# A change to a kernel

A Trainium2 kernel in Tile. Each change is traced through the code before it is run; then its result is given, and at the end why.

## The inputs

From the reference program:

~~~python
D_MODEL = 1024
BATCH = 1
SEQ = 512
DEPTH = 1
GRID_W = 64
NA_HEADS = 8
NA_HEAD_DIM = 64
NA_WIDTH = NA_HEADS * NA_HEAD_DIM
NA_WIN_ROWS_MAX = 8
NA_WIN_COLS = 16
MLA_HEADS = 8
MLA_Q_LORA = 256
MLA_KV_LORA = 128
MLA_NOPE_DIM = 64
MLA_ROPE_DIM = 32
MLA_QK_DIM = MLA_NOPE_DIM + MLA_ROPE_DIM
MLA_V_DIM = 64
MLA_WIDTH = MLA_HEADS * MLA_V_DIM
MLA_Q_BLOCK = 128
ROPE_THETA = 10000.0
IN_SIZES = (NA_WIDTH, NA_WIDTH, NA_WIDTH, MLA_Q_LORA, MLA_KV_LORA, MLA_ROPE_DIM, D_MODEL, D_MODEL)
IN_TOTAL = 3 * NA_WIDTH + MLA_Q_LORA + MLA_KV_LORA + MLA_ROPE_DIM + 2 * D_MODEL
FFN_HIDDEN = -(-8 * D_MODEL // (3 * 256)) * 256
DN_ALPHA = (2.0 * DEPTH) ** 0.25
DN_BETA = (8.0 * DEPTH) ** -0.25
LN_EPS = 1e-5
RMS_EPS = 1e-6
kernel_name = "hybrid_na2d_mla_gated_deepnorm_encoder"
_first_inputs = setup_inputs
_narrow_inputs = setup_inputs
~~~

The reference program's inputs, by name, type and shape:

~~~text
x: float32 [1, 512, 1024]
w_in: float32 [1, 1024, 4000]
b_gate: float32 [1, 2048]
na_rpb: float32 [1, 8, 15, 31]
mla_q_norm: float32 [1, 256]
mla_w_uq: float32 [1, 256, 768]
mla_kv_norm: float32 [1, 128]
mla_w_ukv: float32 [1, 128, 1024]
w_branch_na: float32 [1, 512, 1024]
w_branch_mla: float32 [1, 512, 1024]
w_out: float32 [1, 1024, 1024]
ln1_g: float32 [1, 1024]
ln1_b: float32 [1, 1024]
w_ffn_in: float32 [1, 1024, 5632]
w_ffn_out: float32 [1, 2816, 1024]
ln2_g: float32 [1, 1024]
ln2_b: float32 [1, 1024]
~~~

## The kernel

This version passes the check below.

~~~python
from contextlib import ExitStack
import concourse.bass as bass
import concourse.tile as tile
from concourse import mybir
from concourse._compat import with_exitstack
from concourse.masks import make_identity
F32 = mybir.dt.float32
F32R = mybir.dt.float32r
BF16 = mybir.dt.bfloat16
AF = mybir.ActivationFunctionType
ALU = mybir.AluOpType
AX = mybir.AxisListType
PSUM = bass.MemoryType.PSUM
P = 128
D = 1024
T = 512
KC = D // P
NTB = T // P
H = 8
HD = 64
QK = 96
LAT = 416
FF = 2816
NJ = FF // P
GRID_W = 64
ROWS = T // GRID_W
WIN_C = 16
ALPHA = 2.0 ** 0.25
LN_EPS = 1e-5
RMS_EPS = 1e-6
NA_SCALE = HD ** -0.5
MLA_SCALE = QK ** -0.5
MASKED = -1.0e30
WARM = 8
MLA_STEPS = (4, 1)
NA_PARTS = (
    ((1, 0, 128, 0), (0, 0, 256, 0)),
    ((1, 0, 192, 448), (0, 64, 256, 512)),
    ((1, 0, 192, 192), (0, 64, 256, 256)),
    ((1, 0, 256, 640), (0, 128, 256, 768)),
)
NA_STEPS = (4, 2, 6)
@with_exitstack
def encoder_block(
    ctx: ExitStack,
    tc: tile.TileContext,
    xT, xr, wlat, wv, wqk, wgb, wga, bgate, nabias, rope, gcols, lcols,
    wuq, wukv, wbr_b, wbr_a, wout, ln1, wfi, wfo, ln2, out,
):
    nc = tc.nc
    act, dve, pool, pe = nc.scalar, nc.vector, nc.gpsimd, nc.tensor
    cst = ctx.enter_context(tc.tile_pool(name="cst", bufs=1))
    sb = ctx.enter_context(tc.tile_pool(name="sb", bufs=1))
    ps = ctx.enter_context(tc.tile_pool(name="ps", bufs=1, space=PSUM))
    serial = [0]
    BUFS = dict(raw=2, hi=2, lo=2, X=8, QK=12, V=6, PT=10, SP=6, OT=10, G=8, M=3, Q=4, B=2, u=2, s=24, t=3)
    PBUFS = dict(A=3, S=2, T=2, V=1)
    def st(tag, shape, dt=F32):
        serial[0] += 1
        return sb.tile(shape, dt, tag=tag, name=f"{tag}{serial[0]}", bufs=BUFS[tag])
    def pt(tag):
        serial[0] += 1
        return ps.tile([P, 512], F32, tag="ps" + tag, name=f"ps{tag}{serial[0]}", bufs=PBUFS[tag])
    def f(ap):
        return ap.bitcast(F32)
    def split(raw, hi, lo):
        act.activation(hi, raw, AF.Copy)
        dve.tensor_tensor(out=lo, in0=raw, in1=f(hi), op=ALU.subtract)
    class Weights:
        def __init__(self, src, cols=D, step=512, tags=("raw", "hi", "lo")):
            raw = st(tags[0], [P, cols])
            nc.sync.dma_start(out=raw, in_=src)
            self.step, self.parts = step, []
            whole = tags[1] == "hi" and (st("hi", [P, cols], F32R), st("lo", [P, cols], F32R))
            for c in range(0, cols, step):
                if whole:
                    hi, lo = [t[:, c:c + step] for t in whole]
                else:
                    hi = st(tags[1], [P, step], F32R)
                    lo = st(tags[2], [P, step], F32R)
                split(raw[:, c:c + step], hi, lo)
                self.parts.append((hi, lo))
        def __call__(self, c0, n):
            hi, lo = self.parts[c0 // self.step]
            c0 %= self.step
            return hi[:, c0:c0 + n], lo[:, c0:c0 + n]
    def mm3(o, a, b, first, last, go_on=False):
        (ah, al), (bh, bl) = a, b
        pe.matmul(o, lhsT=ah, rhs=bh, start=first, stop=False, skip_group_check=go_on)
        pe.matmul(o, lhsT=ah, rhs=bl, start=False, stop=False, skip_group_check=go_on)
        pe.matmul(o, lhsT=al, rhs=bh, start=False, stop=last, skip_group_check=go_on)
    zeros = st("M", [P, 512], BF16)
    dve.memset(zeros, 0.0)
    idle = pt("T")
    for i in range(WARM):
        pe.matmul(idle, lhsT=zeros[:, :P], rhs=zeros, start=True, stop=True)
    ident = cst.tile([P, P], F32, name="ident")
    make_identity(nc, ident)
    swap = cst.tile([P, P], F32, name="swap")
    pool.tensor_copy(swap[:, 0:64], ident[:, 64:128])
    pool.tensor_copy(swap[:, 64:128], ident[:, 0:64])
    half_neg = cst.tile([P, 1], F32, name="half_neg")
    pool.memset(half_neg, -0.5)
    inv_n = cst.tile([P, 2], F32, name="inv_n")
    pool.memset(inv_n[:, 0:1], 1.0 / 256)
    pool.memset(inv_n[:, 1:2], 1.0 / 128)
    def rsqrt_eps(src, eps, n=1):
        v = st("s", [P, n])
        pool.tensor_scalar(out=v, in0=src, scalar1=1.0, scalar2=eps, op0=ALU.mult, op1=ALU.add)
        o = st("s", [P, n])
        pool.tensor_tensor(out=o, in0=v, in1=half_neg.broadcast_to([P, n]), op=ALU.pow)
        return o
    xs = []
    latp = [pt(t) for t in ("A", "A", "A", "V")]
    for c in range(KC // 2):
        xraw = st("V", [P, 2, T])
        wraw = st("raw", [P, 2, LAT])
        if c == 0:
            for k in range(2):
                nc.sync.dma_start(out=wraw[:, k, :], in_=wlat[c][:, k, :])
                for t_ in (slice(0, 256), slice(256, 512)) if k == 0 else (slice(0, 512),):
                    nc.sync.dma_start(out=xraw[:, k, t_], in_=xT[c][:, k, t_])
        else:
            nc.sync.dma_start(out=xraw, in_=xT[c])
            nc.sync.dma_start(out=wraw, in_=wlat[c])
        xh = st("X", [P, 2, T], F32R)
        xl = st("X", [P, 2, T], F32R)
        xs.append((xh, xl))
        whs = st("hi", [P, 2, LAT], F32R)
        wls = st("lo", [P, 2, LAT], F32R)
        for k in range(2):
            wh, wl = whs[:, k, :], wls[:, k, :]
            split(wraw[:, k, :], wh, wl)
            for t_ in (slice(0, 256), slice(256, 512)) if c == 0 and k == 0 else (slice(0, 512),):
                split(xraw[:, k, t_], xh[:, k, t_], xl[:, k, t_])
            for tb in range(NTB):
                t_ = slice(tb * P, tb * P + P)
                mm3(latp[tb][:, :LAT], (xh[:, k, t_], xl[:, k, t_]), (wh, wl),
                    c == 0 and k == 0, c == KC // 2 - 1 and k == 1)
    def xk(kc, t_=slice(0, T)):
        h_, l_ = xs[kc // 2]
        return h_[:, kc % 2, t_], l_[:, kc % 2, t_]
    rope_sb = cst.tile([P, 2, NTB, 16], F32, name="rope_sb")
    nc.sync.dma_start(out=rope_sb, in_=rope)
    gc = cst.tile([P, 3], F32, name="gc")
    nc.sync.dma_start(out=gc, in_=gcols)
    bg = cst.tile([P, 16], F32, name="bg")
    nc.sync.dma_start(out=bg, in_=bgate)
    lc = cst.tile([P, 2, KC], F32, name="lc")
    nc.sync.dma_start(out=lc, in_=lcols)
    bgh = cst.tile([P, 16], F32, name="bgh")
    pool.tensor_scalar(out=bgh, in0=bg, scalar1=0.5, scalar2=0.0, op0=ALU.mult, op1=ALU.add)
    def evac_split(psv, hi, lo, scale=1.0):
        act.activation(hi, psv, AF.Copy if isinstance(scale, float) else AF.Identity, scale=scale)
        dve.scalar_tensor_tensor(out=lo, in0=psv, scalar=scale, in1=f(hi), op0=ALU.mult, op1=ALU.subtract)
    def transposed(tag, width, src):
        o = pt(tag)
        for tb in range(NTB):
            pe.transpose(o[:width, tb * P:tb * P + P], src(tb), ident)
        return o
    def evac_v(o, v):
        pv = o.rearrange("p (g b d) -> p g b d", g=4, b=2)
        vv = v.rearrange("p (g b d) -> p g b d", g=4, b=4)
        act.activation(vv[:, :, 0::3, :], pv, AF.Copy)
        dve.tensor_tensor(out=vv[:, :, 1:3, :], in0=pv, in1=f(vv[:, :, 0::3, :]), op=ALU.subtract)
    def values(vs, tag, stat, nk, mov):
        for tp in range(2):
            o = pt(tag)
            for i in range(2):
                tb = tp * 2 + i
                for kc in range(nk):
                    mm3(o[:, i * 256:i * 256 + 256], stat(kc, slice(tb * P, tb * P + P)), mov(kc),
                        kc == 0, kc == nk - 1)
                    if kc % 2 == 1:
                        yield
            v = st("V", [P, 1024], F32R)
            evac_v(o, v)
            vs.append(v)
    def vstat(vs, kc, hh):
        return vs[kc // 2][:, (kc % 2) * 512 + hh * P:(kc % 2) * 512 + hh * P + P]
    def values_na(half, tag):
        ws = [Weights(wv[half, i], D, 512, ("raw", "hi", "lo") if (half, i) != (0, 1) else ("Q", "OT", "OT"))
              for i in range(2)]
        yield from values(vna[half], tag, xk, KC, lambda kc: ws[kc // 4]((kc % 4) * 256, 256))
    def values_mla(half):
        vmla[half] = []
        for _ in values(vmla[half], "A", lambda kc, t_: (ckv[0][:, t_], ckv[1][:, t_]), 1,
                        lambda kc: (uv[0][:, half * 256:half * 256 + 256], uv[1][:, half * 256:half * 256 + 256])):
            pass
    def proj_x(src, o):
        w = Weights(src)
        for kc in range(KC):
            mm3(o, w(kc * P, P), xk(kc), kc == 0, kc == KC - 1)
            yield
    gates = []
    ga = {}
    def gate_b(fc):
        o = pt("A")
        yield from proj_x(wgb[fc], o)
        g = st("G", [P, T])
        act.activation(g, o, AF.Tanh, bias=bgh[:, 8 + fc:9 + fc], scale=0.5)
        gates.append(g)
    def gate_a(fc, tag):
        o = pt("A")
        yield from proj_x(wga[fc], o)
        g = st(tag, [P, T])
        act.activation(g, o, AF.Tanh, bias=bgh[:, fc:fc + 1], scale=0.5)
        ga[fc] = g
    def branch(w, fc, ot, o):
        for kc in range(4):
            mm3(o, w(kc * 256 + (fc % 2) * P, P), ot[kc], kc == 0, kc == 3)
            yield
    def branch_b(pair):
        w = Weights(wbr_b[pair])
        for fc in (2 * pair, 2 * pair + 1):
            o = pt("A")
            yield from branch(w, fc, oB, o)
            dve.scalar_tensor_tensor(out=gates[fc], in0=gates[fc], scalar=1.0, in1=o, op0=ALU.add, op1=ALU.mult)
    filler = []
    def pump(n):
        while n > 0 and filler:
            try:
                next(filler[0])
                n -= 1
            except StopIteration:
                filler.pop(0)
    def drain(gen):
        while any(g is gen for g in filler):
            pump(1)
    vna = [[], []]
    filler.append(values_na(0, "S"))
    pump(2)
    uk = (st("u", [P, 512], F32R), st("u", [P, 512], F32R))
    uv = (st("B", [P, 512], F32R), st("B", [P, 512], F32R))
    uqw = [Weights(wuq[c], 768, 384, ("Q", "PT", "PT")) for c in range(2)]
    ukv_raw = st("Q", [P, 512])
    nc.sync.dma_start(out=ukv_raw, in_=wukv[:, 0:512])
    split(ukv_raw, *uk)
    ukv_raw = st("Q", [P, 512])
    nc.sync.dma_start(out=ukv_raw, in_=wukv[:, 512:1024])
    split(ukv_raw, *uv)
    kr = cst.tile([P, NTB, 32], F32, name="kr")
    latn = []
    for tb in range(NTB):
        ss = st("s", [P, 2])
        junk = st("M", [P, 384])
        act.activation(junk[:, :256], latp[tb][:, 0:256], AF.Square, accum_out=ss[:, 0:1])
        act.activation(junk[:, 256:384], latp[tb][:, 256:384], AF.Square, accum_out=ss[:, 1:2])
        act.activation(kr[:, tb, :], latp[tb][:, 384:416], AF.Copy)
        ms = st("s", [P, 2])
        pool.tensor_tensor(out=ms, in0=ss, in1=inv_n, op=ALU.mult)
        rs = rsqrt_eps(ms, RMS_EPS, 2)
        ln = st("SP", [P, 384])
        dve.tensor_scalar(out=ln[:, 0:256], in0=latp[tb][:, 0:256], scalar1=rs[:, 0:1], scalar2=None, op0=ALU.mult)
        dve.tensor_scalar(out=ln[:, 256:384], in0=latp[tb][:, 256:384], scalar1=rs[:, 1:2], scalar2=None, op0=ALU.mult)
        latn.append(ln)
    kro = cst.tile([P, NTB, 32], F32, name="kro")
    cos, sin = rope_sb[:, 0], rope_sb[:, 1]
    kts = st("M", [P, 4, NTB, 16])
    kt = [kts[:, i] for i in range(4)]
    pool.tensor_tensor(out=kt[0], in0=kr[:, :, 0:16], in1=cos, op=ALU.mult)
    pool.tensor_tensor(out=kt[1], in0=kr[:, :, 16:32], in1=sin, op=ALU.mult)
    pool.tensor_tensor(out=kro[:, :, 0:16], in0=kt[0], in1=kt[1], op=ALU.subtract)
    pool.tensor_tensor(out=kt[2], in0=kr[:, :, 16:32], in1=cos, op=ALU.mult)
    pool.tensor_tensor(out=kt[3], in0=kr[:, :, 0:16], in1=sin, op=ALU.mult)
    pool.tensor_tensor(out=kro[:, :, 16:32], in0=kt[2], in1=kt[3], op=ALU.add)
    pump(100)
    filler.append(gate_b(0))
    latT = []
    for c in range(3):
        o = transposed("T", P, lambda tb: latn[tb][:, c * P:c * P + P])
        hi = st("OT", [P, T], F32R)
        lo = st("OT", [P, T], F32R)
        evac_split(o, hi, lo, gc[:, c:c + 1])
        latT.append((hi, lo))
    ckv = latT[2]
    pump(4)
    q_sb = []
    for tb in range(NTB):
        t_ = slice(tb * P, tb * P + P)
        banks = []
        for half in range(2):
            o = pt("A")
            for c in range(2):
                mm3(o[:, :384], (latT[c][0][:, t_], latT[c][1][:, t_]), uqw[c](half * 384, 384), c == 0, c == 1)
            banks.append(o)
        q = st("Q", [P, H, QK])
        act.activation(q[:, 0:6, 0:64], banks[0][:, :384].rearrange("p (h d) -> p h d", h=6), AF.Copy)
        act.activation(q[:, 6:8, 0:64], banks[1][:, :128].rearrange("p (h d) -> p h d", h=2), AF.Copy)
        h0 = banks[1][:, 128:256].rearrange("p (h d) -> p h d", h=H)
        h1 = banks[1][:, 256:384].rearrange("p (h d) -> p h d", h=H)
        cb = rope_sb[:, 0, tb:tb + 1, :].broadcast_to([P, H, 16])
        sbb = rope_sb[:, 1, tb:tb + 1, :].broadcast_to([P, H, 16])
        tmp = st("M", [P, 4, H, 16])
        dve.tensor_tensor(out=tmp[:, 0], in0=h0, in1=cb, op=ALU.mult)
        dve.tensor_tensor(out=tmp[:, 1], in0=h1, in1=sbb, op=ALU.mult)
        dve.tensor_tensor(out=tmp[:, 2], in0=h1, in1=cb, op=ALU.mult)
        dve.tensor_tensor(out=tmp[:, 3], in0=h0, in1=sbb, op=ALU.mult)
        pool.tensor_tensor(out=q[:, :, 64:80], in0=tmp[:, 0], in1=tmp[:, 1], op=ALU.subtract)
        pool.tensor_tensor(out=q[:, :, 80:96], in0=tmp[:, 2], in1=tmp[:, 3], op=ALU.add)
        q_sb.append(q)
    krT = transposed("T", 32, lambda tb: kro[:, tb, :])
    ksets = []
    for i in range(4):
        kh = st("QK", [QK, T], F32R)
        kl = st("QK", [QK, T], F32R)
        if i == 0:
            evac_split(krT[:32, :], kh[64:96, :], kl[64:96, :])
        else:
            act.activation(kh[64:96, :], krT[:32, :], AF.Copy)
            act.activation(kl[64:96, :], f(ksets[0][1][64:96, :]), AF.Copy)
        ksets.append((kh, kl))
    opairs = {}
    def finish_pv(o, name, h, outs):
        if h % 2 == 0:
            opairs[name] = st("M", [P, T])
        opair = opairs[name]
        main = slice(0, 64) if h % 2 == 0 else slice(64, 128)
        rest = slice(64, 128) if h % 2 == 0 else slice(0, 64)
        tmp = st("M", [P, T])
        act.activation(tmp[main, :], o[rest, :], AF.Copy)
        dve.tensor_tensor(out=opair[main, :], in0=o[main, :], in1=tmp[main, :], op=ALU.add)
        if h % 2 == 1:
            hi = st("OT", [P, T], F32R)
            lo = st("OT", [P, T], F32R)
            split(opair, hi, lo)
            outs.append((hi, lo))
    oB = []
    vmla = {}
    qts = {}
    accs = {}
    def mla_keys(pair):
        o = pt("A")
        c_ = slice(pair * P, pair * P + P)
        mm3(o, (uk[0][:, c_], uk[1][:, c_]), ckv, True, True)
        for e in range(2):
            kh, kl = ksets[(2 * pair + e) % 4]
            evac_split(o[e * 64:e * 64 + 64, :], kh[0:64, :], kl[0:64, :])
    def mla_queries(h):
        qT = transposed("T", QK, lambda tb: q_sb[tb][:, h, :])
        qh = st("QK", [QK, T], F32R)
        ql = st("QK", [QK, T], F32R)
        evac_split(qT[:QK, :], qh, ql, MLA_SCALE)
        qts[h] = (qh, ql)
    def mla_scores(h, half):
        kh, kl = ksets[h % 4]
        qh, ql = qts[h]
        probs = []
        for qb in (2 * half, 2 * half + 1):
            t_ = slice(qb * P, qb * P + P)
            s = pt("S")
            mm3(s, (qh[:, t_], ql[:, t_]), (kh, kl), True, True)
            mx = st("s", [P, 1])
            dve.reduce_max(out=mx, in_=s, axis=AX.X, negate=True)
            pr = st("SP", [P, 512])
            sm = st("s", [P, 1])
            act.activation(pr[:, :512], s, AF.Exp, bias=mx, accum_out=sm)
            rc = st("s", [P, 1])
            dve.reciprocal(out=rc, in_=sm)
            pool.tensor_scalar(out=pr[:, :512], in0=pr[:, :512], scalar1=rc, scalar2=0.0, op0=ALU.mult, op1=ALU.add)
            probs.append(pr)
        return probs
    def mla_apply(h, half, probs, steps):
        pts = []
        for kp in range(2):
            o = pt("T")
            for k in range(2):
                for qb in range(2):
                    kc = 2 * kp + k
                    pe.transpose(o[:, k * 256 + qb * P:k * 256 + qb * P + P], probs[qb][:, kc * P:kc * P + P], ident)
            ph = st("PT", [P, T], F32R)
            pl = st("PT", [P, T], F32R)
            evac_split(o, ph, pl)
            pts.append((ph, pl))
        pump(steps[0])
        if half == 0:
            accs[h] = pt("V")
        o = accs[h][:, half * 256:half * 256 + 256]
        for kc in range(NTB):
            v = vstat(vmla[h // 4], kc, h % 4)
            c_ = slice((kc % 2) * 256, (kc % 2) * 256 + 256)
            pe.matmul(o, lhsT=v, rhs=pts[kc // 2][0][:, c_], start=kc == 0, stop=False)
            pe.matmul(o, lhsT=v, rhs=pts[kc // 2][1][:, c_], start=False, stop=kc == NTB - 1)
        if half == 1:
            finish_pv(accs[h], "B", h, oB)
        pump(steps[1])
    oA = []
    qk = {}
    def na_qk(p):
        qo = pt("A")
        yield from proj_x(wqk[2 * p], qo)
        ko = pt("A")
        yield from proj_x(wqk[2 * p + 1], ko)
        for e in range(2):
            m_ = slice(e * 64, e * 64 + 64)
            r_ = slice(64 - e * 64, 128 - e * 64)
            q = st("QK", [P, T], F32R)
            act.activation(q[m_, :], qo[m_, :], AF.Copy, scale=NA_SCALE)
            dve.scalar_tensor_tensor(out=q[r_, :], in0=qo[m_, :], scalar=NA_SCALE, in1=f(q[m_, :]),
                                     op0=ALU.mult, op1=ALU.subtract)
            kh = st("QK", [P, T], F32R)
            act.activation(kh[m_, :], ko[m_, :], AF.Copy)
            act.activation(kh[r_, :], ko[m_, :], AF.Copy)
            kl = st("QK", [P, T], F32R)
            dve.tensor_tensor(out=kl[m_, :], in0=ko[m_, :], in1=f(kh[m_, :]), op=ALU.subtract)
            act.activation(kl[r_, :], f(kl[m_, :]), AF.Copy)
            qk[2 * p + e] = (q, kh, kl)
    def na_scores(h):
        q, kh, kl = qk[h]
        bias = st("B", [P, 3, 256])
        nc.sync.dma_start(out=bias, in_=nabias[h])
        pr = st("Q", [P, 7 * P])
        pool.memset(pr[0:64, 128:192], 0.0)
        pool.memset(pr[0:64, 384:448], 0.0)
        pool.memset(pr[64:128, 448:512], 0.0)
        pool.memset(pr[64:128, 704:768], 0.0)
        for half in range(2):
            s = pt("S")
            for i in range(2):
                b = half * 2 + i
                k0 = (0, 64, 192, 256)[b]
                t_ = slice(b * P, b * P + P)
                so = s[:, i * 256:i * 256 + 256]
                pe.matmul(so, lhsT=q[:, t_], rhs=kh[:, k0:k0 + 256], start=True, stop=False)
                pe.matmul(so, lhsT=q[:, t_], rhs=kl[:, k0:k0 + 256], start=False, stop=True)
            e = st("SP", [P, 512])
            ev = e.rearrange("p (a b) -> p a b", a=2)
            dve.tensor_tensor(out=ev, in0=s.rearrange("p (a b) -> p a b", a=2),
                              in1=bias[:, half:half + 2, :], op=ALU.add)
            mx = st("s", [P, 2])
            dve.reduce_max(out=mx, in_=ev, axis=AX.X, negate=True)
            sm = st("s", [P, 2])
            for i in range(2):
                act.activation(ev[:, i, :], ev[:, i, :], AF.Exp, bias=mx[:, i:i + 1], accum_out=sm[:, i:i + 1])
            rc = st("s", [P, 2])
            dve.reciprocal(out=rc, in_=sm)
            for i in range(2):
                b = half * 2 + i
                for lo, c0, c1, dst in NA_PARTS[b]:
                    m_ = slice(0, 64) if lo else slice(64, 128)
                    pool.tensor_scalar(out=pr[m_, dst:dst + c1 - c0], in0=ev[m_, i, c0:c1], scalar1=rc[m_, i:i + 1],
                                       scalar2=0.0, op0=ALU.mult, op1=ALU.add)
        return pr
    def na_apply(h, pr, steps):
        o = pt("T")
        for i, c in enumerate((0, 3, 6)):
            pe.transpose(o[:, i * P:i * P + P], pr[:, c * P:c * P + P], ident)
        oh = st("PT", [P, 384], F32R)
        ol = st("PT", [P, 384], F32R)
        evac_split(o[:, :384], oh, ol)
        pump(steps[2])
        o = pt("T")
        pe.transpose(o[:, 64:192], pr[:, 4 * P:5 * P], ident)
        pe.transpose(o[:, 320:448], pr[:, 2 * P:3 * P], ident)
        pe.transpose(o[:, 0:384].rearrange("p (a b) -> p a b", a=2)[:, :, 0:64], pr[:, P:2 * P], swap)
        pe.transpose(o[:, 128:512].rearrange("p (a b) -> p a b", a=2)[:, :, 128:192], pr[:, 5 * P:6 * P], swap)
        ih = st("PT", [P, T], F32R)
        il = st("PT", [P, T], F32R)
        evac_split(o, ih, il)
        pump(steps[0])
        o = pt("V")
        plan = [(0, oh, ol, 0, 0, 192), (3, oh, ol, 192, 320, 192), (1, ih, il, 0, 64, 256), (2, ih, il, 256, 192, 256)]
        for n, (c, a, b, c0, q0, w) in enumerate(plan):
            v = vstat(vna[h // 4], c, h % 4)
            pe.matmul(o[:, q0:q0 + w], lhsT=v, rhs=a[:, c0:c0 + w], start=n == 0, stop=False, skip_group_check=True)
            pe.matmul(o[:, q0:q0 + w], lhsT=v, rhs=b[:, c0:c0 + w], start=False, stop=n == 3, skip_group_check=True)
        finish_pv(o, "A", h, oA)
        pump(steps[1])
    values_mla(0)
    mla_keys(0)
    mla_queries(0)
    pump(8)
    filler.extend(gate_b(fc) for fc in range(1, KC))
    qk_gens = [na_qk(p) for p in range(4)]
    filler.append(qk_gens[0])
    pending = None
    for h in range(H):
        if h + 1 < H:
            if h % 2 == 1:
                mla_keys((h + 1) // 2)
            mla_queries(h + 1)
        if h == 3:
            values_mla(1)
        for half in range(2):
            probs = mla_scores(h, half)
            if pending:
                mla_apply(*pending, MLA_STEPS)
            pending = (h, half, probs)
    drain(qk_gens[0])
    filler.append(qk_gens[1])
    last = pending
    v1 = values_na(1, "A")
    pending = None
    for h in range(H):
        if h % 2 == 1 and h + 1 < H:
            drain(qk_gens[(h + 1) // 2])
        if h == 4:
            drain(v1)
        probs = na_scores(h)
        if last:
            mla_apply(*last, (2, 2))
            last = None
            filler.extend((branch_b(0), branch_b(1), qk_gens[2], v1, branch_b(2), qk_gens[3], branch_b(3)))
            filler.extend(gate_a(fc, ("Q", "Q", "SP", "SP", "V", "V")[fc]) for fc in range(6))
        if pending:
            na_apply(*pending, NA_STEPS)
        pending = (h, probs)
    na_apply(*pending, NA_STEPS)
    pump(1000)
    merged = []
    for fc in range(KC):
        if fc not in ga:
            filler.append(gate_a(fc, "M"))
            pump(100)
        g = ga[fc]
        if fc % 2 == 0:
            w = Weights(wbr_a[fc // 2])
        o = pt("A")
        for _ in branch(w, fc, oA, o):
            pass
        dve.scalar_tensor_tensor(out=g, in0=g, scalar=1.0, in1=o, op0=ALU.add, op1=ALU.mult)
        dve.tensor_tensor(out=g, in0=g, in1=gates[fc], op=ALU.add)
        mh = st("QK", [P, T], F32R)
        ml = st("PT", [P, T], F32R)
        split(g, mh, ml)
        merged.append((mh, ml))
    ACC = ("S", "S", "T", "T", "A", "A", "A", "V")
    def project_out(lhs, n, src, tail, early, apart, weights, between=None):
        held = {}
        def load(k):
            return held.pop(k) if k in held else weights(src[k], k)
        acc = [[pt(ACC[tb * 2 + hf]) for hf in range(2)] for tb in range(NTB)]
        def step(c, w, tb, o, c0, width, first, last):
            t_ = slice(tb * P, tb * P + P)
            mm3(o, (c[0][:, t_], c[1][:, t_]), w(c0, width), first, last)
        for k in range(n - tail):
            w, c = load(k), lhs(k)
            for e, raw, tag, piece in early.get(k, ()):
                held[e] = Weights(src[e], D, piece, (raw, tag, tag))
            if between:
                between(k)
            for tb in range(NTB):
                for hf in range(2):
                    step(c, w, tb, acc[tb][hf], hf * 512, 512, k == 0, False)
        ws = [(lhs(k), load(k)) for k in range(n - tail, n)]
        for tb in range(NTB):
            if apart and tb == NTB - 1:
                extra = pt("S")
                pieces = [(acc[tb][0], 0, 512), (acc[tb][1], 512, 512), (extra[:, :256], 768, 256)]
                widths = (512, 256, 256)
            else:
                pieces = [(acc[tb][0], 0, 512), (acc[tb][1], 512, 512)]
                widths = (512, 512)
            for (o, c0, _), width in zip(pieces, widths):
                for k, (c, w) in enumerate(ws):
                    step(c, w, tb, o[:, :width], c0, width, k == 0 and c0 == 768, k == tail - 1)
            yield tb, pieces
    def rows(src, tag):
        r = []
        for i in range(4):
            t = st(tag[i], [P, 512])
            nc.gpsimd.dma_start(out=t, in_=src[i].partition_broadcast(P))
            r.append(t)
        return r[0:2], r[2:4]
    def moments(stt, eps):
        mv = st("s", [P, 2])
        dve.bn_aggr(out=mv, in_=stt.rearrange("p (n s) -> p n s", s=6))
        return mv[:, 0:1], rsqrt_eps(mv[:, 1:2], eps)
    def normalize(pieces, r, scale):
        stt = st("t", [P, 12])
        for hf, (o, _, _) in enumerate(pieces):
            dve.scalar_tensor_tensor(out=r[hf], in0=o, scalar=scale / ALPHA, in1=r[hf], op0=ALU.mult, op1=ALU.add)
            dve.bn_stats(out=stt[:, 6 * hf:6 * hf + 6], in_=r[hf])
        mean, rs = moments(stt, LN_EPS / ALPHA ** 2)
        for hf in range(2):
            dve.tensor_scalar(out=r[hf], in0=r[hf], scalar1=mean, scalar2=rs, op0=ALU.subtract, op1=ALU.mult)
    def residual_norm(pieces, r, scale, g, b, done):
        for o, c0, width in pieces[:2]:
            dve.scalar_tensor_tensor(out=r[c0 // 512], in0=r[c0 // 512], scalar=scale, in1=o,
                                     op0=ALU.mult, op1=ALU.add)
        cuts = [(0, 512), (512, 512)] if len(pieces) == 2 else [(0, 256), (256, 256), (512, 256), (768, 256)]
        stt = st("t", [P, 6 * len(cuts)])
        for i, (c0, width) in enumerate(cuts):
            rv = r[c0 // 512][:, c0 % 512:c0 % 512 + width]
            if c0 == 768:
                dve.tensor_tensor(out=rv, in0=rv, in1=pieces[2][0], op=ALU.add)
            dve.bn_stats(out=stt[:, 6 * i:6 * i + 6], in_=rv)
        mean, rs = moments(stt, LN_EPS)
        for hf in range(2):
            dve.scalar_tensor_tensor(out=r[hf], in0=r[hf], scalar=mean, in1=g[hf],
                                     op0=ALU.subtract, op1=ALU.mult)
        for c0, width in [(0, 512), (512, 512)] if len(pieces) == 2 else [(0, 512), (512, 256), (768, 256)]:
            hf, c_ = c0 // 512, slice(c0 % 512, c0 % 512 + width)
            dve.scalar_tensor_tensor(out=r[hf][:, c_], in0=r[hf][:, c_], scalar=rs, in1=b[hf][:, c_],
                                     op0=ALU.mult, op1=ALU.add)
            done(c0, width, r[hf][:, c_])
    xres = []
    for tb in range(NTB):
        pair = []
        for hf in range(2):
            t = st("OT", [P, 512])
            nc.gpsimd.dma_start(out=t, in_=xr[tb][:, hf * 512:hf * 512 + 512])
            pair.append(t)
        xres.append(pair)
    x1 = []
    A = [[None] * 2, [None] * 2]
    pieces_of = [[None] * 4, [None] * 4]
    def transpose_half(th):
        if th == 0:
            for i, j in ((1, 0), (0, 0), (0, 1), (1, 1)):
                A[i][j] = (st("X", [P, 1024], F32R), st("X", [P, 1024], F32R))
        for c in range(KC // 2):
            o = pt(("S", "T")[c % 2])
            for k in range(2):
                fc = 2 * c + k
                for i in range(2):
                    pe.transpose(o[:, k * 256 + i * P:k * 256 + i * P + P],
                                 x1[2 * th + i][fc // 4][:, (fc % 4) * P:(fc % 4) * P + P], ident)
            c_ = slice((c % 2) * 512, (c % 2) * 512 + 512)
            hi, lo = A[th][c // 2]
            g = st("G", [P, 512])
            gain, offset = lc[:, 0, 2 * c:2 * c + 2], lc[:, 1, 2 * c:2 * c + 2]
            act.activation(g[:, 0:256], o[:, 0:256], AF.Identity, scale=gain[:, 0:1], bias=offset[:, 0:1])
            if th == 0:
                act.activation(g[:, 256:512], o[:, 256:512], AF.Identity, scale=gain[:, 1:2], bias=offset[:, 1:2])
            else:
                dve.tensor_scalar(out=g[:, 256:512], in0=o[:, 256:512], scalar1=gain[:, 1:2], scalar2=offset[:, 1:2],
                                  op0=ALU.mult, op1=ALU.add)
            split(g, hi[:, c_], lo[:, c_])
            pieces_of[th][c] = g
    def block(p, i):
        t = st("V" if p > 0 else "X", [P, D])
        nc.sync.dma_start(out=t, in_=wfi[p][:, i, :])
        return t
    turn = [0]
    def wide_tags():
        turn[0] += 1
        return ("hi", "lo") if (turn[0] + 1) // 2 % 2 == 0 else ("Q", "Q")
    def wide(src, sign=1.0, tags=None):
        tags = tags or wide_tags()
        hi = st(tags[0], [P, D], F32R)
        lo = st(tags[1], [P, D], F32R)
        act.activation(hi, src, AF.Copy, scale=sign)
        if sign == 1.0:
            dve.tensor_tensor(out=lo, in0=src, in1=f(hi), op=ALU.subtract)
        else:
            dve.scalar_tensor_tensor(out=lo, in0=src, scalar=sign, in1=f(hi), op0=ALU.mult, op1=ALU.subtract)
        return hi, lo
    ws = [None, None]
    def first_weights(k):
        if k in (1, 3):
            e = k // 2
            tags = (("Q", "Q"), ("hi", "lo"))[e]
            ws[e] = [wide(block(0, i), 1.0, tags) for i in ((0, 3), (1, 2))[e]]
    OUT_EARLY = {1: ((4, "X", "V", D),), 2: ((5, "X", "V", D),), 3: ((6, "X", "V", D), (7, "X", "QK", 512))}
    for tb, pieces in project_out(lambda k: merged[k], KC, wout, 4, OUT_EARLY, False,
                                  lambda src, k: Weights(src, D, D, ("raw", "Q", "Q")) if k == 0 else Weights(src),
                                  first_weights):
        if tb == 2:
            transpose_half(0)
        normalize(pieces, xres[tb], 0.5)
        x1.append(xres[tb])
    def hidden(p):
        if p > 8:
            t = st("X", [P, 2, T])
            return t[:, 0, :], t[:, 1, :]
        tag = ("u", "B", "SP", "SP", "SP", "PT", "PT", "PT", "OT")[p]
        return st(tag, [P, T]), st(tag, [P, T])
    def product(o, a, w, first, last, columns=(0, 1)):
        for g in columns:
            for kc in range(4):
                c = slice(g * 512 + kc * P, g * 512 + kc * P + P)
                mm3(o[:, g * 256:g * 256 + 256], (w[0][:, c], w[1][:, c]), a(kc),
                    first and g == 0 and kc == 0, last and kc == 3, True)
    def gated(h, e, th, gate, up):
        sg = st("M", [P, 256])
        act.activation(sg, gate, AF.Silu)
        dve.tensor_tensor(out=h[e][:, th * 256:th * 256 + 256], in0=sg, in1=up, op=ALU.mult)
    hT = [hidden(0)]
    banks = [[pt("A"), pt("A")], [pt("A"), pt("V")]]
    for th in range(2):
        for e in range(2):
            for kh in range(2):
                if (th, e, kh) == (0, 1, 1):
                    transpose_half(1)
                w, a = ws[e][kh], A[th][kh]
                for g in range(2):
                    for kc in range(4):
                        c = slice(g * 512 + kc * P, g * 512 + kc * P + P)
                        t = slice(kc * 256, kc * 256 + 256)
                        mm3(banks[e][g][:, th * 256:th * 256 + 256], (w[0][:, c], w[1][:, c]), (a[0][:, t], a[1][:, t]),
                            kh == 0 and kc == 0, kh == 1 and kc == 3, True)
            gated(hT[0], e, th, banks[e][0][:, th * 256:th * 256 + 256], banks[e][1][:, th * 256:th * 256 + 256])
    s_ = [[], [], [], []]
    def split_sum(n, src):
        tag = "QK" if n < 3 else "PT"
        hi, lo = st(tag, [P, 512], F32R), st(tag, [P, 512], F32R)
        split(src, hi, lo)
        s_[n].append((hi, lo))
    def x_sums():
        for i in range(2):
            a11, a12 = pieces_of[0][i], pieces_of[0][2 + i]
            a21, a22 = pieces_of[1][i], pieces_of[1][2 + i]
            dve.tensor_tensor(out=a22, in0=a21, in1=a22, op=ALU.subtract)
            split_sum(0, a22)
            dve.tensor_tensor(out=a21, in0=a11, in1=a21, op=ALU.subtract)
            split_sum(2, a21)
            dve.tensor_tensor(out=a11, in0=a11, in1=a22, op=ALU.subtract)
            split_sum(1, a11)
            dve.tensor_tensor(out=a12, in0=a12, in1=a11, op=ALU.subtract)
            split_sum(3, a12)
        return [chunk(a) for a in s_]
    def chunk(a):
        def get(kc):
            if isinstance(a, list):
                hi, lo = a[kc // 2]
                t = slice((kc % 2) * 256, (kc % 2) * 256 + 256)
            else:
                hi, lo = a
                t = slice(kc * 256, kc * 256 + 256)
            return hi[:, t], lo[:, t]
        return get
    a11, a12, a22 = chunk(A[0][0]), chunk(A[0][1]), chunk(A[1][1])
    sides = []
    def strassen(p):
        h = hidden(p)
        hT.append(h)
        o1, o2, o3 = [pt(t) for t in (("A", "A", "A") if p % 2 == 0 else ("S", "S", "T"))]
        b11, b12, b22, b21 = [block(p, i) for i in range(4)]
        q1 = st("G", [P, 512])
        def c11():
            dve.tensor_tensor(out=q1, in0=o2, in1=q1, op=ALU.add)
            gated(h, 0, 0, q1[:, 0:256], q1[:, 256:512])
        product(o1, a11, wide(b11, -1.0), True, True)
        act.activation(q1, o1, AF.Copy, scale=-1.0)
        if p == 1:
            product(o2, a12, wide(b21), True, True)
            c11()
            sides.extend(x_sums())
        yield
        s1, s2, s3, s4 = sides
        t3 = st("raw", [P, D])
        dve.tensor_tensor(out=t3, in0=b12, in1=b22, op=ALU.add)
        product(o3, s3, wide(t3), True, True)
        t2 = st("raw", [P, D])
        dve.tensor_tensor(out=t2, in0=b11, in1=t3, op=ALU.add)
        product(o1, s2, wide(t2), False, True)
        v = st("G", [P, 512])
        act.activation(v, o1, AF.Copy)
        if p > 1:
            w21 = wide(b21)
            product(o2, a12, w21, True, True, (0, 1) if p < NJ // 2 - 1 else (0,))
        if 1 < p < NJ // 2 - 1:
            c11()
        dve.tensor_tensor(out=b12, in0=b11, in1=b12, op=ALU.add)
        product(o1, s1, wide(b12), False, True)
        w = st("G", [P, 512])
        act.activation(w, o1, AF.Copy)
        if p == NJ // 2 - 1:
            product(o2, a12, w21, True, True, (1,))
            c11()
        yield
        product(o1, s4, wide(b22), False, True)
        gated(h, 1, 0, o1[:, 0:256], o1[:, 256:512])
        dve.tensor_tensor(out=w, in0=w, in1=o3, op=ALU.subtract)
        gated(h, 1, 1, w[:, 0:256], w[:, 256:512])
        dve.tensor_tensor(out=t2, in0=t2, in1=b21, op=ALU.add)
        product(o3, a22, wide(t2), False, True)
        dve.tensor_tensor(out=v, in0=o3, in1=v, op=ALU.subtract)
        gated(h, 0, 1, v[:, 0:256], v[:, 256:512])
        yield
    runs = [strassen(p) for p in range(1, NJ // 2)]
    next(runs[0])
    for i, r in enumerate(runs):
        next(r)
        if i + 1 < len(runs):
            next(runs[i + 1])
        next(r)
    def hidden_part(k):
        tag = "PT" if k < NJ - 6 else "QK"
        hi, lo = st(tag, [P, T], F32R), st(tag, [P, T], F32R)
        split(hT[k // 2][k % 2], hi, lo)
        return hi, lo
    g1, b1 = rows(ln1, ("G",) * 4)
    g2, b2 = rows(ln2, ("G",) * 4)
    def affine(k):
        if 1 < k < 10:
            r, hf = x1[(k - 2) // 2], k % 2
            dve.tensor_tensor(out=r[hf], in0=r[hf], in1=g1[hf], op=ALU.mult)
            dve.tensor_tensor(out=r[hf], in0=r[hf], in1=b1[hf], op=ALU.add)
    for tb, pieces in project_out(hidden_part, NJ, wfo, 6, {k: ((15 + k, "raw", "X", D),) for k in (1, 2, 3)}, True,
                                  lambda src, k: Weights(src, D, D, ("raw",) + wide_tags()), affine):
        residual_norm(pieces, x1[tb], ALPHA, g2, b2,
                      lambda c0, width, y: nc.sync.dma_start(out=out[tb * P:tb * P + P, c0:c0 + width], in_=y))
_INS = ["xT", "xr", "wlat", "wv", "wqk", "wgb", "wga", "bgate", "nabias", "rope", "gcols", "lcols",
        "wuq", "wukv", "wbr_b", "wbr_a", "wout", "ln1", "wfi", "wfo", "ln2"]
_OUTS = [((T, D), "float32")]
def _layout(inputs):
    import numpy as np
    tok = np.arange(T).reshape(ROWS, GRID_W // 8, 8).transpose(1, 0, 2).reshape(-1)
    x = inputs["x"][0][tok]
    d = {}
    d["xT"] = x.T.reshape(KC // 2, 2, P, T).transpose(0, 2, 1, 3)
    d["xr"] = x.reshape(NTB, P, D)
    w = inputs["w_in"][0]
    def packed(m, cols):
        k, n = m.shape
        return m.reshape(k // P, P, n // cols, cols).transpose(2, 1, 0, 3).reshape(n // cols, P, k // P * cols)
    pe_order = np.concatenate([np.arange(0, 8), np.arange(16, 24), np.arange(8, 16), np.arange(24, 32)])
    latcols = np.concatenate([np.arange(1536, 1920), 1920 + pe_order])
    d["wlat"] = w[:, latcols].reshape(KC // 2, 2, P, LAT).transpose(0, 2, 1, 3)
    v = w[:, 1024:1536].reshape(2, 4, P, 2, 256)
    d["wv"] = v.transpose(3, 0, 2, 1, 4).reshape(2, 2, P, 1024)
    qk = w[:, 0:1024].reshape(D, 2, 4, P).transpose(0, 2, 1, 3).reshape(D, 1024)
    d["wqk"] = packed(qk, P)
    d["wga"] = packed(w[:, 1952:2976], P)
    d["wgb"] = packed(w[:, 2976:4000], P)
    d["bgate"] = inputs["b_gate"][0].reshape(16, P).T
    d["gcols"] = np.concatenate([inputs["mla_q_norm"][0].reshape(2, P), inputs["mla_kv_norm"][0].reshape(1, P)]).T
    uq = inputs["mla_w_uq"][0].reshape(256, H, QK)
    rot = uq[:, :, 64 + pe_order].reshape(256, H, 2, 16).transpose(0, 2, 1, 3).reshape(256, 256)
    d["wuq"] = np.concatenate([uq[:, :, :64].reshape(256, 512), rot], axis=1).reshape(2, P, 768)
    ukv = inputs["mla_w_ukv"][0].reshape(P, H, 2, 64)
    d["wukv"] = ukv.transpose(0, 2, 1, 3).reshape(P, 1024)
    d["wbr_a"] = packed(inputs["w_branch_na"][0], 256)
    d["wbr_b"] = packed(inputs["w_branch_mla"][0], 256)
    d["wout"] = inputs["w_out"][0].reshape(KC, P, D)
    fi = inputs["w_ffn_in"][0].reshape(2, 4, P, 2, NJ // 2, 2, P).transpose(4, 2, 0, 5, 3, 1, 6)
    fi = fi.reshape(NJ // 2, P, 2, 2, D)
    d["wfi"] = np.stack([fi[:, :, 0, 0], fi[:, :, 0, 1], fi[:, :, 1, 1], fi[:, :, 1, 0]], axis=2)
    d["wfo"] = inputs["w_ffn_out"][0].reshape(NJ, P, D)
    d["lcols"] = np.stack([inputs["ln1_g"][0], inputs["ln1_b"][0]]).reshape(2, KC, P).transpose(2, 0, 1)
    d["ln1"] = np.stack([inputs["ln1_g"][0], inputs["ln1_b"][0]]).reshape(4, 512)
    d["ln2"] = np.stack([inputs["ln2_g"][0], inputs["ln2_b"][0]]).reshape(4, 512)
    r, c = tok // GRID_W, tok % GRID_W
    freq = np.float32(10000.0) ** (-np.arange(0, 16, 2, dtype=np.float32) / np.float32(16))
    ang = np.concatenate([r[:, None].astype(np.float32) * freq, c[:, None].astype(np.float32) * freq], axis=1)
    tab = np.stack([np.cos(ang), np.sin(ang)]).astype(np.float32)
    d["rope"] = tab.reshape(2, NTB, P, 16).transpose(2, 0, 1, 3)
    rpb = inputs["na_rpb"][0]
    parts = []
    for b, k0 in ((0, 0), (1, 64), (3, 256)):
        q, k = np.arange(b * P, b * P + P)[:, None], np.arange(k0, k0 + 256)[None, :]
        start = np.clip(c[q] - WIN_C // 2, 0, GRID_W - WIN_C)
        inside = (c[k] >= start) & (c[k] < start + WIN_C)
        dr = r[k] - r[q] + 7
        dc = np.where(inside, c[k] - c[q] + WIN_C - 1, 0)
        parts.append(np.where(inside, rpb[:, dr, dc], np.float32(MASKED)))
    d["nabias"] = np.stack(parts, axis=2)
    return d, tok
def kernel(**inputs):
    import numpy as _np
    import concourse.bacc as _bacc
    import concourse.tile as _tile
    from concourse import mybir as _mybir
    from concourse.bass_utils import run_bass_kernel_spmd as _run
    data, tok = _layout({k: _np.asarray(v) for k, v in inputs.items()})
    nc = _bacc.Bacc("TRN2", target_bir_lowering=False, num_devices=1)
    arrays, args = {}, []
    for name in _INS:
        a = _np.ascontiguousarray(data[name])
        arrays[f"in_{name}_dram"] = a
        args.append(nc.dram_tensor(f"in_{name}_dram", a.shape, _mybir.dt.from_np(a.dtype), kind="ExternalInput").ap())
    for i, (shape, dtype) in enumerate(_OUTS):
        dt = _mybir.dt.from_np(_np.dtype(dtype))
        args.append(nc.dram_tensor(f"out_{i}_dram", shape, dt, kind="ExternalOutput").ap())
    with _tile.TileContext(nc) as tc:
        encoder_block(tc, *args)
    r = _run(nc, [arrays], core_ids=[0])
    got = r.results[0]["out_0_dram"]
    y = _np.empty_like(got)
    y[tok] = got
    return y[None]
~~~

## The check

Each version is built for the chip and then run in the instruction-level simulator with its race detector on. The run must end, and the outputs must be finite and agree with the reference within bounds. A version can fail by a data race, a semaphore race, a deadlock, NaN or inf, wrong values, a read of memory that it has not written, or a refusal by the build. The simulator fills memory that was never written with NaN and refuses most reads of bytes that still belong to an earlier tile. Tile gives a tile its slot at its first write; tiles of one tag take their slots in the order in which the code first writes them, while other ready work may be reordered; a deadlock over slots is found when the kernel is built.

## Change 1, to the kernel above

~~~diff
--- before.py
+++ after.py
@@ -349,7 +349,10 @@
         for qb in (2 * half, 2 * half + 1):
             t_ = slice(qb * P, qb * P + P)
             s = pt("S")
-            mm3(s, (qh[:, t_], ql[:, t_]), (kh, kl), True, True)
+            pe.matmul(s, lhsT=qh[:, t_], rhs=kh, start=True, stop=False)
+            pe.matmul(s, lhsT=qh[:, t_], rhs=kl, start=False, stop=False)
+            for i in range(3):
+                pe.matmul(s, lhsT=ql[32 * i:32 * i + 32, t_], rhs=kh[32 * i:32 * i + 32, :], start=False, stop=i == 2)
             mx = st("s", [P, 1])
             dve.reduce_max(out=mx, in_=s, axis=AX.X, negate=True)
             pr = st("SP", [P, 512])
~~~

### Trace

1. The diff has one hunk, in `mla_scores`. The third matmul of `mm3` (`lhsT=al, rhs=bh`, here `ql[:, t_]` against `kh`, contraction 96) becomes three matmuls of contraction 32 over partitions 0:32, 32:64 and 64:96. All five matmuls write `s = pt("S")`, one PSUM bank of [128, 512] fp32. Tiles read: `qh`, `ql`, `kh`, `kl`, tag "QK", shape [96, 512], F32R. No tile, tag or pool size is added. `skip_group_check` was `go_on=False` and is now not passed.

2. Is the sum the same? Before: qh·kh + qh·kl + ql·kh over rows 0..95. After: the first two terms are the same calls, and the third is ql[0:32]·kh[0:32] + ql[32:64]·kh[32:64] + ql[64:96]·kh[64:96]. Rows 0..95 are each covered once since QK = 96 = 3·32. Only the fp32 order of addition differs.

3. Accumulation flags, for h=0, half=0, qb=0 (`t_` = 0:128): start is True, False, False, False, False, and stop is False, False, False, False, True (`stop=i == 2`). The first matmul has 128 output partitions and 512 columns, so it clears the written-bits of the whole bank on all four quadrants and then sets them. The four later ones find the bits set and add. The middle trip h=3, qb=2 (`t_` = 256:384, `ksets[3]`) and the last trip h=7, qb=3 (`t_` = 384:512, `ksets[7 % 4]` = `ksets[3]`) repeat this, each on a fresh `pt("S")`. One group is open per bank.

4. Who writes the bytes read? `ql` is written whole by `evac_split(qT[:QK, :], qh, ql, MLA_SCALE)`. `kh[64:96, :]` is written in the `ksets` loop, and `kh[0:64, :]` by `mla_keys`: pair 0 before the head loop, and pair (h+1)//2 at odd h. The new slices are subsets of what the removed matmul read at the same point, so no unwritten byte is reached.

5. Operand legality. For i = 0, 1, 2 both `lhsT` and `rhs` start at partition 0, 32, 64, with 32 rows each. `lhsT` is [32, 128], `rhs` is [32, 512], and the output is [128, 512] from PSUM partition 0, one bank. The Trainium skill, "TensorE: Matmul & The Clock Gate", puts the row tile position at the operands' SBUF start partition, one of 0/32/64/96. The positions are (0,0), (32,0) and (64,0), all allowed. Nothing here points to a refusal by the build.

6. Neighbours on TensorE. The same page states that K=32 slices at partitions 32i:32i+32 land in distinct row groups and run concurrently, starting about 4 ns apart. It also states that matmuls start and end in program order. That order does not keep them from overlapping: matmul i=1 starts while i=0 still streams its 512 columns, and i=2 starts while both do.

7. Do the overlapping matmuls share a bank? All three have output `s`, partitions 0..127, columns 0..511, so they share one bank and all four quadrants. The Trainium skill, "PSUM — Partial Sum Buffer", says that different row tiles cannot access one bank at the same time and that software must synchronize them. It reports the collision error for two TensorE writes from different row tiles of one tiling mode into one bank × quadrant, at 4 or more fp32 columns per matmul. This case has 512 columns.

8. Does anything order them? The three calls are consecutive in `for i in range(3)`, with no instruction or wait written between them. Tile serializes same-bank pairs from two engines, but gives two TensorE instructions queue order only, which is not enough across row tiles. The first exposed pair is i=0 (rows 0:32) and i=1 (rows 32:64), at h=0, qb=0. The pattern recurs on all 8·2·2 = 32 score blocks. The suspicion stands as a PSUM bank conflict.

9. Remaining places. The second matmul spans rows 0:96 and i=0 uses rows 0:32, so they share row group 0 and are not the disjoint-tile case. The reader `dve.reduce_max(out=mx, in_=s, ...)` is on another engine, and Tile makes it wait on the writers of `s`. The removed matmul carried no hand-written wait. Slot use of "S" (2 bufs) and "QK" (12 bufs) and the first-write order are unchanged, so no new slot cycle forms.

10. Weighing. The arithmetic, flags, shapes and reads close in steps 2 to 5. One fault remains: unordered TensorE writes from row tiles 0, 32 and 64 into the bank of `s`, present on every schedule from the first `mla_scores` call. Wrong values could only follow from it. The printed lines do not show whether the build or the race detector reports it. The forecast is a data race of the PSUM bank conflict kind.

Verdict before the run: it fails with a data race (chance of passing: 10 in 100).

### Result

The version failed with a data race.

~~~text
PsumBankConflict: PSUM bank conflict (core 0): PE WRITE(psS134_711) and the earlier PE WRITE(psS134_711) both use PSUM bank 6, partitions 0-31, and nothing orders them: the earlier instruction is PE instruction #322 and engine PE is only synchronized with PE instructions through #310. PSUM collision: two Tensor Engine matmuls from different row tiles (stationary operands at SBUF partitions 0 and 32, tiling mode 32x128) write the same PSUM bank quadrant (partitions 0-127 and 0-127) without ordering. The PE array runs different row tiles of one tiling mode concurrently; on trn2 this is NRT error 1004 (PSUM_COLLISION) at 4 or more fp32 columns per matmul and silently wrong sums at 1-2 columns.
Prior Instruction I-714 :  PE Matmult wait:S[DVE_49]>=66 out=[dt.float32@psS134_711_set:[[512, 128], [1, 512]]] in=[dt.float32r@QK114_635_set:[[512, 32], [1, 512]], dt.float32r@QK129_685_set:[[512, 32], [1, 128]]] start_tensor_calc=False stop_tensor_calc=False tile_size=(32, 128) tile_position=(0, 0) 
Current Instruction I-715 :  PE Matmult out=[dt.float32@psS134_711_set:[[512, 128], [1, 512]]] in=[dt.float32r@QK114_635_set+16384:[[512, 32], [1, 512]], dt.float32r@QK129_685_set+16384:[[512, 32], [1, 128]]] start_tensor_calc=False stop_tensor_calc=False tile_size=(32, 128) tile_position=(32, 0) 
~~~

## Trying a fix

Steps 7 and 8 found it: #322 (I-714) and I-715 are i=0 and i=1, tile positions (0, 0) and (32, 0), both writing `psS134_711`, bank 6. Each row tile must finish before the next starts; a read of `s` by another engine supplies that wait.

~~~diff
--- before.py
+++ after.py
@@ -350,9 +350,12 @@
             t_ = slice(qb * P, qb * P + P)
             s = pt("S")
-            pe.matmul(s, lhsT=qh[:, t_], rhs=kh, start=True, stop=False)
-            pe.matmul(s, lhsT=qh[:, t_], rhs=kl, start=False, stop=False)
+            pe.matmul(s, lhsT=qh[:, t_], rhs=kh, start=True, stop=False, skip_group_check=True)
+            pe.matmul(s, lhsT=qh[:, t_], rhs=kl, start=False, stop=False, skip_group_check=True)
+            mx = st("s", [P, 1])
             for i in range(3):
-                pe.matmul(s, lhsT=ql[32 * i:32 * i + 32, t_], rhs=kh[32 * i:32 * i + 32, :], start=False, stop=i == 2)
-            mx = st("s", [P, 1])
+                pe.matmul(s, lhsT=ql[32 * i:32 * i + 32, t_], rhs=kh[32 * i:32 * i + 32, :], start=False, stop=True,
+                          skip_group_check=True)
+                if i < 2:
+                    dve.tensor_copy(mx, s[:, 0:1])
             dve.reduce_max(out=mx, in_=s, axis=AX.X, negate=True)
             pr = st("SP", [P, 512])
~~~

Each `tensor_copy` waits for its matmul, and the next matmul overwrites the column read, so it waits for the copy; both pairs are ordered through VectorE. The written-bits stay set, so the sum is unchanged. `mx` is then overwritten by `reduce_max`, with no added tile. The new risk is reopening a stopped group, but `product` on `o1` already does so with `skip_group_check=True` and a read between. That precedent outweighs the risk. Chance of passing: 90 in 100.

The patched version passed the check.

The run confirms that one VectorE read of `s` after i=0 and one after i=1 order the three row tiles, and that `stop=True` with `skip_group_check=True` keeps the sum within bounds. The patched version was not run on a chip. The patch cures the fault and keeps the 32-row split. It gives up the overlap of the row tiles, which one shared bank does not allow. The printed code shows no other place to mend.

## Why change 1 failed

The deciding rule is in the Trainium skill, "PSUM — Partial Sum Buffer": different row tiles may not write one bank quadrant at once, and software must order them. Before the change, the three matmuls of `mm3` shared the bank too, but each read rows 0:96 from partition 0, one row tile, where queue order suffices.

A trn2 chip would be harmed by the failing version (not run): that page reports error 1004 from 4 fp32 columns, and these matmuls write 512.

The trace in hindsight. Steps 7 and 8 decided it and hold: one bank and all four quadrants for three row tiles, with no wait between them. The tile names place the pair in the block h=0, qb=0: counting `serial`, `QK114` is `kh` of `ksets[0]`, `QK129` is `ql` of `mla_queries(0)`, and `psS134` is the first `pt("S")` of `mla_scores`. The result settles the doubt of step 10 about who reports the conflict: the build accepted the operands, as step 5 expected, and the race check stopped at the pair. The patched version bears out step 2 as well: with the pairs ordered, the split sum agrees with the reference within bounds.

To carry over. When a change cuts a matmul's contraction into slices that fall in different row tiles of the array, check whether those matmuls write the same PSUM bank and quadrant with no wait between them. Queue order on TensorE does not keep different row tiles of one tiling mode apart.
